# A change to a kernel

A Trainium2 kernel in Tile. Each change is traced through the code before it is run; then its result is given, and at the end why.

## The inputs

From the reference program:

~~~python
D_MODEL = 1024
BATCH = 1
SEQ = 1024
DEPTH = 1
HEAD_DIM = 64
NSA_HEADS = 8
NSA_KV = 2
NSA_REP = NSA_HEADS // NSA_KV
RWKV_HEADS = 8
NSA_WIDTH = NSA_HEADS * HEAD_DIM
RWKV_WIDTH = RWKV_HEADS * HEAD_DIM
MIX_WIDTH = NSA_WIDTH + RWKV_WIDTH
KV_WIDTH = NSA_KV * HEAD_DIM
ROPE_DIM = HEAD_DIM // 4
ROPE_THETA = 500000.0
CMP_BLOCK = 32
CMP_STRIDE = 16
CMP_HIDDEN = 256
SEL_BLOCK = 64
SEL_TOPK = 8
WINDOW = 512
Q_BLOCK = 128
DECAY_RANK = 64
ICLR_RANK = 64
RWKV_SHIFT_WIDTH = 3 * RWKV_WIDTH + DECAY_RANK + ICLR_RANK
IN_SIZES = (NSA_WIDTH, KV_WIDTH, KV_WIDTH, KV_WIDTH, KV_WIDTH, KV_WIDTH, KV_WIDTH,
            3 * NSA_HEADS, NSA_WIDTH, RWKV_SHIFT_WIDTH, RWKV_WIDTH)
IN_WIDTH = sum(IN_SIZES)
SCALE = HEAD_DIM ** -0.5
RMS_EPS = 1e-6
GN_EPS = 64e-5
NEG_INF = -1e30
FORCE_BONUS = 1e3
kernel_name = "hymba_nsa_rwkv7_hybrid"
_drawn_inputs = setup_inputs
def setup_inputs(seed: int = 0) -> dict:
    key = jax.random.key(seed)
    ks = jax.random.split(key, 24)
    f32 = jnp.float32
    def nrm(k, shape, scale):
        return jax.random.normal(k, shape, f32) * scale
    L = DEPTH
    return {
        "x": nrm(ks[0], (BATCH, SEQ, D_MODEL), 1.0),
        "norm_g": 1.0 + nrm(ks[1], (L, D_MODEL), 0.05),
        "w_in": nrm(ks[2], (L, D_MODEL, IN_WIDTH), D_MODEL ** -0.5),
        "cmp_pos_k": nrm(ks[3], (L, CMP_BLOCK, HEAD_DIM), 0.1),
        "cmp_w1_k": nrm(ks[4], (L, CMP_BLOCK * HEAD_DIM, CMP_HIDDEN), (CMP_BLOCK * HEAD_DIM) ** -0.5),
        "cmp_w2_k": nrm(ks[5], (L, CMP_HIDDEN, HEAD_DIM), CMP_HIDDEN ** -0.5),
        "cmp_pos_v": nrm(ks[6], (L, CMP_BLOCK, HEAD_DIM), 0.1),
        "cmp_w1_v": nrm(ks[7], (L, CMP_BLOCK * HEAD_DIM, CMP_HIDDEN), (CMP_BLOCK * HEAD_DIM) ** -0.5),
        "cmp_w2_v": nrm(ks[8], (L, CMP_HIDDEN, HEAD_DIM), CMP_HIDDEN ** -0.5),
        "shift_mu": jax.random.uniform(ks[9], (L, RWKV_SHIFT_WIDTH), f32),
        "decay_w0": jax.random.uniform(ks[10], (L, RWKV_WIDTH), f32, -4.0, 1.0),
        "decay_up": nrm(ks[11], (L, DECAY_RANK, RWKV_WIDTH), 0.1 * DECAY_RANK ** -0.5),
        "iclr_a0": nrm(ks[12], (L, RWKV_WIDTH), 0.5),
        "iclr_up": nrm(ks[13], (L, ICLR_RANK, RWKV_WIDTH), 0.5 * ICLR_RANK ** -0.5),
        "k_k": 0.85 + nrm(ks[14], (L, RWKV_WIDTH), 0.05),
        "k_a": 1.0 + nrm(ks[15], (L, RWKV_WIDTH), 0.05),
        "r_k": nrm(ks[16], (L, RWKV_WIDTH), 0.1),
        "gn_w": 1.0 + nrm(ks[17], (L, RWKV_WIDTH), 0.05),
        "gn_b": nrm(ks[18], (L, RWKV_WIDTH), 0.02),
        "w_out": nrm(ks[19], (L, MIX_WIDTH, D_MODEL), MIX_WIDTH ** -0.5),
        "final_g": 1.0 + nrm(ks[20], (D_MODEL,), 0.05),
    }
def setup_inputs(seed=0):
    import zlib
    import numpy as np
    out = dict(_drawn_inputs(seed))
    spreads = {}
    factors = {'cmp_pos_k': 8.0,
     'cmp_w1_k': 3.713,
     'cmp_w2_k': 3.753,
     'cmp_pos_v': 6.011,
     'decay_up': 8.0,
     'k_k': 6.378,
     'k_a': 2.952,
     'gn_w': 3.099,
     'gn_b': 7.681}
    for name, (base, spread) in spreads.items():
        noise = np.random.default_rng([zlib.crc32(name.encode()), seed]).standard_normal(out[name].shape)
        drawn = base * np.exp(spread * noise) if base else spread * noise
        out[name] = __import__('jax').numpy.asarray(drawn.astype(out[name].dtype))
    for name, factor in factors.items():
        out[name] = (out[name] * factor).astype(out[name].dtype)
    return out
~~~

## The kernel

This version passes the check below. Parts that the changes do not touch are left out, as marked.

~~~python
import math
from contextlib import ExitStack
import numpy as np
import concourse.bass as bass
import concourse.tile as tile
from concourse import mybir
from concourse.masks import make_identity
FT = mybir.dt.float32
FR = mybir.dt.float32r
BF = mybir.dt.bfloat16
I32 = mybir.dt.int32
AF = mybir.ActivationFunctionType
OP = mybir.AluOpType
# ... lines 14 to 16 left out
S = 1024
D = 1024
# ... lines 19 to 23 left out
def shape_constants():
# ... lines 25 to 28 left out
    inv = f32(500000.0) ** (-np.arange(half, dtype=f32) / f32(half))
# ... lines 30 to 63 left out
def trunk_kernel(ctx, tc, x, norm_g, w_in, cmp_pos_k, cmp_w1_k, cmp_w2_k, cmp_pos_v, cmp_w1_v,
# ... lines 65 to 67 left out
    V, A, G, T = nc.vector, nc.scalar, nc.gpsimd, nc.tensor
    def plain(a):
        return a.bitcast(FT) if a.dtype == FR else a
    def dma(o, i):
        return nc.sync.dma_start(plain(o), plain(i))
# ... lines 73 to 75 left out
    def pool(stack, name, side=None, space=None, bufs=1):
        kw = dict(name=name, bufs=bufs, reuse_waits="tile")
# ... lines 78 to 81 left out
        return stack.enter_context(tc.tile_pool(**kw))
    const = ctx.enter_context(tc.tile_pool(name="const", bufs=1, side="left"))
    small = ctx.enter_context(tc.tile_pool(name="small", bufs=2, side="left"))
    dram = ctx.enter_context(tc.tile_pool(name="dram", bufs=1, space=DRAM))
    proj_stack, start_stack, rwkv_stack, elem_stack = (ExitStack() for _ in range(4))
    pj = pool(proj_stack, "pj", "left")
# ... lines 88 to 90 left out
    def st(dt=FT, name="st"):
        return pj.tile([128, 512], dt, tag="st", name=name, bufs=3)
    def mm(o, l, r, start=True, stop=True):
        return T.matmul(o, l, r, start=start, stop=stop)
# ... lines 95 to 155 left out
        V.tensor_scalar(ii, v.bitcast(I32), 1, None, op0=OP.arith_shift_right)
# ... lines 157 to 173 left out
    dQ = dram.tile([512, S], FT, name="dQ")
    dU = dram.tile([128, 3, 512], FR, name="dU")
    dG = dram.tile([2, 40, S], FR, name="dG")
    dQH = dram.tile([512, S], FR, name="dQH")
    dQL = dram.tile([512, S], FR, name="dQL")
    dKH = [dram.tile([128, S], FR, name=f"dKH{b}") for b in range(2)]
    dKL = [dram.tile([128, S], FR, name=f"dKL{b}") for b in range(2)]
    dKC = [dram.tile([128, S], FT, name=f"dKC{b}") for b in range(2)]
    dKF = [dram.tile([128, S], FT, name=f"dKF{b}") for b in range(2)]
# ... lines 183 to 190 left out
    wv = w_in.rearrange("l (k p) c -> p (l k) c", p=128)
    gt = const.tile([128, 8, 24], FT, name="gt")
    def start_stage():
        sp = pool(start_stack, "start", "right")
# ... lines 195 to 201 left out
        wh, wl = [], []
        raws = []
        for q in range(4):
            dma(xts[q + 1], xr[q + 1])
            raw = sp.tile([128, 2, 280], FT, name=f"vr{q}")
# ... lines 207 to 215 left out
        for raw in raws:
# ... lines 217 to 223 left out
        for t in range(8):
            xt = xts[t]
# ... lines 226 to 241 left out
            pv = p.rearrange("p (k t) -> p k t", t=128)
            A.activation(hh[half][:, :, o], pv, AF.Copy)
            V.tensor_tensor(hl[half][:, :, o], pv, hh[half][:, :, o].bitcast(FT), op=OP.subtract)
        for t in range(8):
            half, o = t // 4, slice((t % 4) * 128, (t % 4) * 128 + 128)
            if t == 5:
                prepare_constants(prow)
                G.tensor_copy(pair01, pair)
            p = psJ("pv")
            for k in range(8):
                a, b = hh[half][:, k, o], hl[half][:, k, o]
                mm(p[:, :280], a, wh[k], start=(k == 0), stop=False)
                mm(p[:, :280], b, wh[k], start=False, stop=False)
                mm(p[:, :280], a, wl[k], start=False, stop=(k == 7))
            vs_ = st()
            A.activation(vs_[:, 0:256], p[:, 0:256], AF.Copy)
# ... lines 258 to 260 left out
        V.tensor_scalar(gt, gt, 0.5, 0.5, op0=OP.mult, op1=OP.add)
        up = sp.tile([128, 3, 512], FR, name="up")
        for i in range(2):
            A.activation(up[:, i, :], ups[i], AF.Copy)
            r = slice(i * 64, i * 64 + 64)
            G.tensor_tensor(up[r, 2, :], ups[i][r], up[r, i, :].bitcast(FT), op=OP.subtract)
        dma(dU, up)
        ar_ = sp.tile([40, 2, S], FT, name="augr")
        dma(ar_, aug.rearrange("b p t -> p b t"))
# ... lines 270 to 291 stand in the diff
                for k in range(8):
                    wh, wl = (t[:, k % 4, :] for t in self.w[k // 4])
                    a, b = hh[half][:, k, :], hl[half][:, k, :]
                    mm(p, wh, a, start=(k == 0), stop=False)
                    yield
                    mm(p, wl, a, start=False, stop=False)
                    yield
                    mm(p, wh, b, start=False, stop=(k == 7))
                    if k == 7:
                        self.use(p, half)
# ... lines 302 to 320 stand in the diff
        def through(self, name):
            last = [g.name for g in self.groups].index(name)
            while self.at < last or (self.at == last and self.gen is not None):
                self.step(1)
    def shifted(i, outs):
        last = []
        def use(p, half):
            mt = pj.tile([128, 513], FT, tag="mt", name="mt", bufs=1)
            if half == 0:
                G.memset(mt[:, 0:1], 0.0)
            else:
                G.tensor_copy(mt[:, 0:1], last[0])
            A.activation(mt[:, 1:513], p, AF.Copy, scale=mu(i))
            if half == 0:
                last.append(small.tile([128, 1], FT, tag="last", name="last"))
                G.tensor_copy(last[0], mt[:, 512:513])
            V.scalar_tensor_tensor(outs[half], p, omm(i), mt[:, 0:512], op0=OP.mult, op1=OP.add)
        return use
    wS = pj.tile([128, S], FR, name="wS")
    aS = pj.tile([128, S], FR, name="aS")
    up_f = {}
    state = [None]
    HP = [slice(0, 64), slice(64, 128)]
    OP_ = [slice(64, 128), slice(0, 64)]
    def r2(name, bufs, shape=(128, 512), dt=FT):
        return rw.tile(list(shape), dt, tag=name, name=name, bufs=bufs)
    def e2(name, bufs, shape=(128, 512)):
        return re.tile(list(shape), FT, tag=name, name=name, bufs=bufs)
    def s2t():
        return e2("s2", 5)
    def psb1(tag, bufs=1):
        return lambda name: rps.tile([128, 512], FT, tag=tag, name=name, bufs=bufs)
    psE, psB, psN, psC, psY = psb1("E"), psb1("B", 2), psb1("N"), psb1("C"), psb1("Y")
    def v3(t, n=64):
        return t.rearrange("p (c t) -> p c t", t=n)
    FI = (slice(0, 256), slice(256, 512))
    def wkv_load(n):
        fp, qd = n // 4, n % 4
        ts_ = slice(qd * 256, qd * 256 + 256)
        rkv = [e2("mix" + "rkv"[i], 2) for i in range(3)]
        for i in range(3):
            dma(rkv[i].rearrange("p (f t) -> p f t", f=2),
                dM[i].rearrange("f p t -> p f t")[:, 2 * fp:2 * fp + 2, ts_])
        if qd == 0:
            up_f[fp] = rw.tile([128, 3, 256], FR, tag="up", name="up", bufs=1)
            dma(up_f[fp], dU[:, :, fp * 256:fp * 256 + 256])
        U[n] = dict(rkv=rkv)
    def wkv_elementwise(n):
        fp, qd = n // 4, n % 4
        r, k, v = U[n]["rkv"]
        hs = slice(qd * 256, qd * 256 + 256)
        up = up_f[fp]
        sq = s2t()
        for fi in range(2):
            A.activation(sq[:, FI[fi]], k[:, FI[fi]], AF.Square, scale=kkc(2 * fp + fi))
        p = psE("pss")
        for c in range(4):
# ... lines 378 to 383 stand in the diff
        p = psE("pw")
        for fi in range(2):
            fs = slice(fi * 128, fi * 128 + 128)
            mm(p[:, FI[fi]], up[:, 0, fs], wS[:, hs], stop=False)
            mm(p[:, FI[fi]], up[0:64, 2, fs], wS[0:64, hs], start=False)
        cum = s2t()
        for fi in range(2):
# ... lines 391 to 401 stand in the diff
            mm(p[:, FI[fi]], up[:, 1, fs], aS[:, hs], stop=False)
            mm(p[:, FI[fi]], up[64:128, 2, fs], aS[64:128, hs], start=False)
        th = s2t()
        for fi in range(2):
            A.activation(th[:, FI[fi]], p[:, FI[fi]], AF.Tanh, bias=ha0(2 * fp + fi), scale=0.5)
        yield
        pn = psE("pn")
        for c in range(4):
            T.transpose(pn[:, c * 128:(c + 1) * 128], rn[:, c * 128:(c + 1) * 128], ident)
        kkn = s2t()
        for fi in range(2):
            V.scalar_tensor_tensor(kkn[:, FI[fi]], k[:, FI[fi]], kkc(2 * fp + fi), pn[:, FI[fi]],
# ... lines 414 to 438 stand in the diff
        U[n].update(ar=ar, bk=bk, PC=PC, v=v, dg=dg)
        yield
        p = psE("pbon")
        mm(p, ones2, rk)
        sv = s2t()
        V.tensor_tensor(sv, p, v, op=OP.mult)
        dma(dS[n], sv)
        yield
    def wkv_products(n):
        u = U[n]
        ar, bk, v = u["ar"], u["bk"], u["v"]
        g = [r2(f"g{e}", 3, (128, 8, 2, 64)) for e in range(2)]
        cr = r2("cr", 1, (128, 8, 32))
        dA = dram.tile([2, 2, 8, 32, 32], FT, tag="dA", name="dA", bufs=2)
        dT = dram.tile([2, 2, 8, 32, 32], FT, tag="dT", name="dT", bufs=2)
        for q in range(2):
            p = [psB("pp"), psB("pp")]
            for c in range(4):
                for e in range(2):
                    l = bk[HP[e], q * 4 + c, e:e + 2, :].rearrange("p a t -> p (a t)")
                    mm(p[e][:, c * 128:(c + 1) * 128], l, ar[HP[e], q * 4 + c, :, :])
# ... lines 460 to 465 left out
        V.tensor_tensor(b2, b2, u["PC"].unsqueeze(2).to_broadcast([128, 8, 128]), op=OP.mult)
        b3 = bk[64:128, :, 2, :]
        G.tensor_tensor(b3, b3, u["PC"][64:128].unsqueeze(2).to_broadcast([64, 8, 64]), op=OP.mult)
# ... lines 469 to 479 left out
        tmp = r2("ltmp", 1, (128, 80))
        tt = r2("tt", 2, (128, 8, 64))
        yield
        for e in range(2):
            G.memset(tt[e * 64 + 32:e * 64 + 64, :, 0:32], 0.0)
        for j in range(31):
            m, n = j // 4 + 1, 31 - j
            tv = tmp[:, :m * n].rearrange("p (m n) -> p m n", n=n)
            G.tensor_tensor(tv, la[:, j:j + 1, j + 1:].to_broadcast([128, m, n]),
                            lt[:, :m, j:j + 1].to_broadcast([128, m, n]), op=OP.mult)
            G.tensor_tensor(lt[:, :m, j + 1:], lt[:, :m, j + 1:], tv, op=OP.add)
# ... lines 491 to 497 left out
                    dT[e, b].rearrange("c s t -> s c t"))
        u.update(g=g, tt=tt, cr=cr)
        yield
    def wkv_values(n):
        u = U[n]
# ... lines 503 to 508 stand in the diff
                T.transpose(p[e][:, c * 64:(c + 1) * 64],
                            bk[HP[e], c, e:e + 2, :].rearrange("p a t -> p (a t)"), ident[HP[e], HP[e]])
        for e in range(2):
            A.activation(bt[e].rearrange("p a b -> p (a b)"), p[e], AF.Copy)
        yield
        p = psB("pvt")
        for c in range(8):
            for e in range(2):
                mm(p[OP_[e], c * 64:(c + 1) * 64], v[HP[e], c * 64:(c + 1) * 64], center[HP[e], HP[e]])
        for e in range(2):
            A.activation(x1[e][OP_[e]].rearrange("p a b -> p (a b)"), p[OP_[e]], AF.Copy)
        u.update(x1=x1, bt=bt)
        yield
    def wkv_inverse(n):
        u = U[n]
        tt, cr = u["tt"], u["cr"]
        t11 = r2("t11", 1, (128, 8, 32))
        for e in range(2):
            rows = slice(e * 64, e * 64 + 32)
            V.transpose(t11[rows], tt[rows, :, 0:32])
        yield
        p = psN("px")
        for c in range(8):
            for e in range(2):
                rows, orow = slice(e * 64, e * 64 + 32), slice(e * 64 + 32, e * 64 + 64)
                mm(p[orow, c * 32:(c + 1) * 32], cr[rows, c, :], t11[rows, c, :])
        xs = t11
        for e in range(2):
            orow = slice(e * 64 + 32, e * 64 + 64)
            A.activation(xs[orow].rearrange("p a b -> p (a b)"), p[orow, :256], AF.Copy)
        yield
        p = psN("pt12")
        for c in range(8):
            for e in range(2):
                rows, orow = slice(e * 64, e * 64 + 32), slice(e * 64 + 32, e * 64 + 64)
                mm(p[rows, c * 32:(c + 1) * 32], xs[orow, c, :], tt[orow, c, 32:64])
        for e in range(2):
            rows = slice(e * 64, e * 64 + 32)
            V.tensor_copy(tt[rows, :, 32:64], p[rows, :256].rearrange("p (c t) -> p c t", t=32))
        yield
    def wkv_chain(n):
# ... lines 550 to 558 stand in the diff
            pc = psC("pc")
            pv = pc[:, 0:384].rearrange("p (f w) -> p f w", w=192)
            z = small.tile([128, 2, 64], FT, tag="z", name="z", bufs=1)
            sl = (c, 4 + c)
            for fi, e in pairs:
                mm(pv[HP[e], fi, 0:64], g[e][:, sl[fi], 0, :], x1[e][:, sl[fi], :])
            V.tensor_copy(z, pv[:, :, 0:64])
            for fi, e in pairs:
                o = slice(sl[fi] * 64, sl[fi] * 64 + 64)
                mm(py[HP[e], o], x1[e][HP[e], sl[fi], :], ar[HP[e], sl[fi], 1, :], start=(fi == 0),
                   stop=False)
            yield
            for fi, e in pairs:
                mm(pv[HP[e], fi, 64:128], tt[HP[e], sl[fi], :], z[HP[e], fi, :])
            to, at_ = (x1, c + 1) if c < 3 else (U[n + 1]["x1"], 0) if qd < 3 else (None, 0)
            if to:
                for fi, e in pairs:
                    mm(pv[HP[e], fi, 128:192], dg[HP[e], sl[fi], :], x1[e][HP[e], sl[fi], :],
                       start=(fi == 0), stop=False)
            V.tensor_copy(x1[0][HP[0], c:8:4, :], pv[HP[0], :, 64:128])
            A.activation(x1[1][HP[1], c:8:4, :], pv[HP[1], :, 64:128], AF.Copy)
            yield
            if to:
                for fi, e in pairs:
                    mm(pv[HP[e], fi, 128:192], bt[e][:, sl[fi], :], x1[e][:, sl[fi], :],
                       start=False, stop=(fi == 1))
                V.tensor_copy(to[0][HP[0], at_:8:4, :], pv[HP[0], :, 128:192])
                A.activation(to[1][HP[1], at_:8:4, :], pv[HP[1], :, 128:192], AF.Copy)
            for fi, e in pairs:
                o = slice(sl[fi] * 64, sl[fi] * 64 + 64)
                mm(py[HP[e], o], x1[e][:, sl[fi], :], g[e][:, sl[fi], 1, :], start=False,
                   stop=(fi == 1))
            if c == 3:
                sq, y = r2("nq", 1), r2("ny", 1)
                A.activation(sq, py, AF.Square)
                for fi in range(2):
                    A.activation(y[:, FI[fi]], py[:, FI[fi]], AF.Copy, scale=gnw(2 * fp + fi))
                u.update(sq=sq, y=y)
            yield
    def wkv_norm(n):
        u = U[n]
        fp, qd, sq, y = n // 4, n % 4, u["sq"], u["y"]
        p = psN("pvar")
        for c in range(4):
# ... lines 603 to 608 stand in the diff
        pn = psN("pyn")
        for c in range(4):
            T.transpose(pn[:, c * 128:(c + 1) * 128], rs[:, c * 128:(c + 1) * 128], ident)
        sv = r2("nq", 1)
        dma(sv, dS[n])
        V.tensor_tensor(y, y, pn, op=OP.mult)
        for fi in range(2):
            V.scalar_tensor_tensor(y[:, FI[fi]], y[:, FI[fi]], gnb(2 * fp + fi), sv[:, FI[fi]],
                                   op0=OP.add, op1=OP.add)
        dma(dY.rearrange("f p t -> p f t")[:, 2 * fp:2 * fp + 2, qd * 256:qd * 256 + 256],
            y.rearrange("p (f t) -> p f t", f=2))
        yield
    def silu2(dst):
        def use(p, half):
            o = st(name="silu")
            A.activation(o, p, AF.Tanh, scale=0.5)
            V.scalar_tensor_tensor(o, o, 1.0, p, op0=OP.add, op1=OP.mult)
            dma(dst[:, half * 512:half * 512 + 512], o)
        return use
    def split_out(scale, dfull, dh, dl, rows0):
        def use(p, half):
            hs = slice(half * 512, half * 512 + 512)
            a, ah, al = st(FT, "spa"), st(FR, "sph"), st(FR, "spl")
            A.activation(a, p, AF.Copy, scale=scale)
# ... lines 633 to 641 left out
    def rotate(n, srcs, dhs, dls):
        rows = 16 * n
        ct, sn = c4([128, S], FT, "ropc"), c4([128, S], FT, "rops")
        for i, tb in enumerate((ct, sn)):
            dma(tb[:rows], rope[i:i + 1].to_broadcast([n, 16, S]))
        a, w = c4([128, S], FT, "ropa"), c4([128, S], FT, "ropw")
        per = n // len(srcs)
        for i, sr in enumerate(srcs):
            v = sr.rearrange("(h d) t -> h d t", d=64)
            dma(a[i * per * 16:(i + 1) * per * 16], v[:, 0:16, :])
            for h in range(per):
                o = (i * per + h) * 16
                dma(w[o:o + 8], v[h, 8:16, :])
                dma(w[o + 8:o + 16], v[h, 0:8, :])
        yield
        G.tensor_tensor(a[:rows], a[:rows], ct[:rows], op=OP.mult)
        G.tensor_tensor(w[:rows], w[:rows], sn[:rows], op=OP.mult)
        yield
        G.tensor_tensor(a[:rows], a[:rows], w[:rows], op=OP.add)
        h_, l_ = c4([128, S], FR, "roph"), c4([128, S], FR, "ropl")
        G.tensor_copy(h_[:rows], a[:rows])
        yield
        G.tensor_tensor(l_[:rows], a[:rows], h_[:rows].bitcast(FT), op=OP.subtract)
        for i in range(len(srcs)):
            for d, t in ((dhs[i], h_), (dls[i], l_)):
                dma(d.rearrange("(h d) t -> h d t", d=64)[:, 0:16, :],
                    t[i * per * 16:(i + 1) * per * 16])
        yield
    def compress(b, w1, w2):
        kc = []
        for g in range(2):
            k2 = c4([128, S], FT, "kc2")
            dma(k2[0:64, :], dKC[b][g * 64:g * 64 + 64, :])
            dma(k2[64:128, 0:1023], dKC[b][g * 64:g * 64 + 64, 1:1024])
            kc.append(k2.rearrange("p (b s) -> p s b", s=16))
        w1v = w1.rearrange("l (u p) c -> p (l u) c", p=128)
        w2t = cp.tile([128, 2, 64], FT, tag="w2", name="w2", bufs=1)
        dma(w2t, w2.rearrange("l (n p) d -> p (l n) d", p=128))
        s2 = cp.tile([128, 2, 126], FT, tag="cs2", name="cs2", bufs=1)
        def load(q):
            wt = c4([128, 4, 256], FT, "w1")
            dma(wt, w1v[:, q * 4:q * 4 + 4, :])
            return wt
        def pick(q):
# ... lines 686 to 702 stand in the diff
            wt = ready.pop(0)
            for u in range(4):
                for n in range(2):
                    mm(p[:, n * 126:n * 126 + 126], wt[:, u, n * 128:(n + 1) * 128],
                       xt[:, u].rearrange("p g b -> p (g b)"), start=(q == 0 and u == 0 and n == 0),
# ... lines 708 to 715 stand in the diff
        V.scalar_tensor_tensor(s2, s2, 1.0, p2, op0=OP.add, op1=OP.mult)
        yield
        p = psE("pcm2")
        if b == 0:
            G.memset(kcD, 0.0)
            for n in range(2):
                for e in range(2):
                    mm(p[e * 64:e * 64 + 64, :126], w2t[:, n, :], s2[:, n, :], start=(n == 0),
                       stop=(n == 1))
            for e in range(2):
                es = slice(e * 64, e * 64 + 64)
                A.activation(kcD[es, :, e, 0:63], p[es, :126].rearrange("p (g b) -> p g b", g=2),
                             AF.Copy, scale=0.5)
        else:
            V.memset(vc, 0.0)
            for n in range(2):
                for g in range(2):
                    mm(p[g * 64:g * 64 + 63, :64], s2[:, n, g * 63:g * 63 + 63], w2t[:, n, :],
                       start=(n == 0), stop=(n == 1))
            for g in range(2):
                A.activation(vc[g * 64:g * 64 + 63, :], p[g * 64:g * 64 + 63, :64], AF.Copy, scale=0.5)
        yield
    K1, K2, vt = {}, {}, []
    def load_keys(b):
        for g in range(2):
            gs = slice(g * 64, g * 64 + 64)
            k1 = ka.tile([128, S], FR, name=f"k1{b}{g}")
# ... lines 743 to 745 left out
        for g in range(2):
            gs = slice(g * 64, g * 64 + 64)
            k2 = ka.tile([104, S], FR, name=f"k2{b}{g}")
# ... lines 749 to 755 left out
    def load_queries(i, n):
        L = {"n": n}
# ... lines 758 to 762 left out
        L["q1"] = aq.tile([128, 8, 128], FR, tag="q1", name="q1", bufs=2)
        dma(L["q1"][0:64], hv)
        dma(L["q1"][64:128], lv)
        for b in range(2):
            L["q2", b] = aq.tile([104, 8, 128], FR, tag="q2", name="q2", bufs=3)
            if n == 0:
                G.tensor_copy(L["q2", b][0:64], L["q1"][0:64].bitcast(FT))
            else:
                dma(L["q2", b][0:64], hv)
        return L
    def compressed(i, L):
        p = psM("pcs")
        mm(p, identb, cmb[:, i:i + 1, :].to_broadcast([128, 8, 64]), stop=False)
        for j in range(4):
            mm(p[:, j * 128:(j + 1) * 128], L["qt"][:, j, :],
# ... lines 778 to 781 left out
        V.tensor_reduce(m8, s8, axis=AX.X, op=OP.max)
        pe = h2("pc", 2, (128, 8, 64))
        V.tensor_tensor(pe, s8, m8.unsqueeze(2).to_broadcast([128, 8, 64]), op=OP.subtract)
        A.activation(pe, pe, AF.Exp)
        z8 = sm.tile([128, 8], FT, tag="z8", name="z8")
        V.tensor_reduce(z8, pe, axis=AX.X, op=OP.add)
        V.reciprocal(z8, z8)
        if i == 0:
            V.tensor_scalar(z8, z8, row31, None, op0=OP.mult)
        gv = gt[:, i, :].rearrange("p (h b) -> p h b", b=3)[:, :, 0]
        pw = h2("pc", 2, (128, 4, 2, 64))
        if i >= 4:
            V.tensor_tensor(pe, pe, z8.unsqueeze(2).to_broadcast([128, 8, 64]), op=OP.mult)
            sp = sm.tile([128, 2, 68], FT, tag="sp", name="sp")
            V.memset(sp[:, :, 0:4], 0.0)
            V.tensor_reduce(sp[:, :, 4:68], pe.rearrange("p (g r) c -> p g c r", g=2),
                            axis=AX.X, op=OP.add)
            a4 = sp[:, :, 4:68].rearrange("p g (j k) -> p g j k", k=4)
            b4 = sp[:, :, 0:64].rearrange("p g (j k) -> p g j k", k=4)
            im = sm.tile([128, 2, 16], FT, tag="im", name="im")
            hf_ = sm.tile([128, 2, 16], FT, tag="imh", name="imh")
            V.tensor_reduce(im, a4[:, :, :, 0:3], axis=AX.X, op=OP.add)
            V.tensor_tensor(hf_, a4[:, :, :, 3], b4[:, :, :, 3], op=OP.add)
            V.scalar_tensor_tensor(im, hf_, 0.5, im, op0=OP.mult, op1=OP.add)
            V.tensor_tensor(im, im, impb[:, (i - 4) * 16:(i - 3) * 16].unsqueeze(1)
                            .to_broadcast([128, 2, 16]), op=OP.add)
# ... lines 808 to 819 left out
        V.tensor_tensor(pw.rearrange("p r g c -> p g r c"), pe.rearrange("p (g r) c -> p g r c", g=2),
                        pg.rearrange("p (g r) -> p g r", g=2).unsqueeze(3)
                        .to_broadcast([128, 2, 4, 64]), op=OP.mult)
# ... lines 823 to 838 left out
    def row_max(i, b, L):
        k0 = span(i, b)
# ... lines 841 to 843 left out
        q1 = L["q1"]
# ... lines 845 to 880 left out
        V.tensor_tensor(L["q2", b][64:104], p[64:104, None, :128].to_broadcast([40, 8, 128]),
                        rowsel[64:104, :].unsqueeze(2).to_broadcast([40, 8, 128]), op=OP.mult)
        yield
    def row_max_pieces(i, b):
        k0 = span(i, b)
# ... lines 886 to 890 left out
    class Branch:
# ... lines 892 to 909 left out
        def values(self, kt):
            if kt == 0:
                self.po = psO("po")
            pr = self.pr.pop(kt)
            for g in range(2):
                mm(self.po[g * 64:g * 64 + 64, :], vt[self.b][:, self.k0 + kt, g * 64:g * 64 + 64],
                   pr[:, g * 512:(g + 1) * 512], start=(kt == 0), stop=(kt == self.nk - 1))
            if kt == 0:
                self.acc = pr
            else:
                s = a2("acc", 2, (128, 1024)) if kt == 1 else self.acc
                G.tensor_tensor(s, self.acc, pr, op=OP.add)
                self.acc = s
            if kt == self.nk - 1:
                self.ps = a2("pos", 1)
                A.activation(self.ps, self.po, AF.Copy)
# ... lines 926 to 963 left out
    def load_w_out():
        wn = w_out.rearrange("l (n x) c -> (l n) x c", x=512)
        for k in (4, 5, 6, 7, 0, 1, 2, 3):
            raw = f4([128, D], FT, "wor")
            if k < 4:
                for g in range(2):
                    r0 = g * 256 + k * 64
# ... lines 971 to 991 left out
        G.tensor_tensor(yr, yr, sr, op=OP.mult)
        A.activation(yr, yr, AF.Copy, scale=0.5)
        split_mix(i, 4, yr)
    def output(i, tags=(0, 0)):
        mh, ml = mix[i]
        xt = f4([128, D], FT, "xt")
# ... lines 998 to 1037 left out
    def g_wda():
        ts = [None, None]
        sh = shifted(12, ts)
        def use(p, half):
# ... lines 1042 to 1044 left out
            lo = st(FR)
            A.activation(t[0:64], t[0:64], AF.Tanh)
            for r, o, d in ((HP[0], HP[1], wS), (HP[1], HP[0], aS)):
                A.activation(d[r, hs], t[r], AF.Copy)
                V.tensor_tensor(lo[r], t[r], d[r, hs].bitcast(FT), op=OP.subtract)
                dma(d[o, hs], lo[r])
        return Group("wda", [(C_WD, 128, 0)], use)
    def g_gr(f):
        return Group(f"gr{f}", [(C_GR + f * 128, 128, 0)], silu2(dSR[f]))
    def g_kc(b):
        def use(p, half):
            a = st(name="kca")
            A.activation(a, p, AF.Copy)
            dma(dKC[b][:, half * 512:half * 512 + 512], a)
        return Group(f"kc{b}", [((C_KC, C_VC)[b], 128, 0)], use)
    def g_k(b):
        return Group(("ks", "kw")[b], [((C_KS, C_KW)[b], 128, 0)], split_out(1.0, dKF[b], dKH[b], dKL[b], 0))
    def g_q(r):
        return Group(f"q{r}", [(C_Q + r * 128, 128, 0)], split_out(0.125, dQ, dQH, dQL, r * 128))
    def g_gn(r):
        return Group(f"gn{r}", [(C_GN + r * 64, 64, 0), (C_GN + 256 + r * 64, 64, 64)], silu2(dSG[r]))
    groups = ([g_wda()] + [g_rkv(f, i) for f in range(4) for i in range(3)] + [g_kc(0), g_kc(1)]
              + [g_k(0), g_k(1)] + [g_q(r) for r in range(4)] + [g_gn(r) for r in range(4)]
# ... lines 1068 to 1074 stand in the diff
        with tc.high_priority(offset=100000):
            return next(gen, None)
    def whole(gen):
        with tc.high_priority(offset=100000):
            for _ in gen:
                pass
    def weave(n, sides, quota):
        chain = wkv_chain(n)
        for j in range(12):
            with tc.high_priority(offset=200000):
                next(chain)
            filler.step(quota // 2)
            for gen in sides.get(j, ()):
                piece(gen)
            filler.step(quota - quota // 2)
        whole(chain)
# ... lines 1091 to 1095 left out
    cmp_stack = ExitStack()
    def c4(shape, dt, name):
        return cp.tile(shape, dt, tag="c4", name=name, bufs=6)
    def load_masks():
        for h, (m, src) in enumerate(((maskb.rearrange("p a b -> p (a b)"), 0),
                                      (cmb.rearrange("p a b -> p (a b)"), L_CM))):
            lc = st(name="lc")
            dma(lc, late[:, src:src + 512])
            G.tensor_copy(m, lc)
    def open_keys():
        nonlocal cp
        elem_stack.close()
        cp = pool(cmp_stack, "cp", "right")
    cp = None
    filler.through("v1")
    wkv_load(0)
    wkv_load(1)
# ... lines 1113 to 1184 stand in the diff
    sm = pool(ctx, "sm", "right", bufs=2)
    ps = pool(ctx, "ps2", "right", PSUM)
    def psb(tag, bufs):
        return lambda name: ps.tile([128, 512], FT, tag=tag, name=name, bufs=bufs)
    psT, psS, psM = psb("T", 2), psb("S", 2), psb("M", 2)
    PEQ = {mybir.EngineType.PE}
    nmt = [[ka.tile([128, 104], FT, name=f"nm{b}{j}") for j in range(2)] for b in range(2)]
    for b in range(2):
        for j in range(2):
            G.memset(nmt[b][j][:, 0:96], 0.0)
# ... lines 1195 to 1197 left out
    G.memset(ones64, 1.0)
    keep = ka.tile([128, L_END - L_IMP], FT, name="keep")
    impb, row31, rowsel = keep[:, 0:64], keep[:, 64:65], keep[:, 65:73]
    aq_stack = ExitStack()
    aq = pool(aq_stack, "aq", "right")
    def h2(name, bufs, shape=(128, 512)):
        return aq.tile(list(shape), FT, tag=name, name=name, bufs=bufs)
    TILES = (1, 5, 4, 3, 6, 2, 7, 0)
    with tc.manual_schedule(engines=PEQ):
        L = load_queries(TILES[0], 0)
# ... lines 1208 to 1212 left out
        comp, rm0, rm1 = compressed(TILES[0], L), row_max(TILES[0], 0, L), row_max(TILES[0], 1, L)
        filler.step(36)
        for gen, n in ((comp, 10), (rm0, 5), (rm0, 5), (comp, 5), (rm0, 5), (rm0, 5), (comp, 5),
                       (rm1, 5), (rm1, 5), (rm1, 5), (rm1, 5), (rm0, 8), (rm1, 0)):
            next(gen)
            filler.step(n)
        for gen in (comp, rm0, rm1):
# ... lines 1220 to 1222 left out
    at = pool(ctx, "at", "left")
# ... lines 1224 to 1227 left out
        return pso.tile([128, 512], FT, tag="P", name=name, bufs=1)
    def a2(name, bufs, shape=(128, 512)):
        return at.tile(list(shape), FT, tag=name, name=name, bufs=bufs)
    def f4(shape, dt, name):
        return at.tile(shape, dt, tag="f4", name=name, bufs=2)
    def w4(shape, dt, name):
        return at.tile(shape, dt, tag="w4", name=name, bufs=16)
# ... lines 1235 to 1237 left out
    class Side:
        def __init__(self):
            self.pieces = []
        def add(self, gen, n, start=0.0, stop=1.0):
            for k in range(n):
                self.pieces.append((start + (stop - start) * (k + 0.5) / n, len(self.pieces), gen))
        def at(self, gen, steps, nk):
# ... lines 1245 to 1251 left out
    def run(br, side):
        for kt in range(br.nk):
            br.scores(kt)
            late_values.append((br, kt))
            side.emit((kt + 0.6) / br.nk)
            if len(late_values) > 1:
                u, k = late_values.pop(0)
                u.values(k)
            side.emit((kt + 1) / br.nk)
    before = None
    wout = load_w_out()
    with tc.manual_schedule(engines=PEQ):
        for n, i in enumerate(TILES):
# ... lines 1265 to 1268 left out
            for b in range(2):
                side = Side()
# ... lines 1271 to 1288 left out
            L = L1
# ... lines 1290 to 1302 left out
def kernel(**inputs):
# ... lines 1304 to 1308 left out
    for name in _INS + _CONST:
        a = np.ascontiguousarray(given[name])
        arrays[f"in_{name}_dram"] = a
        args.append(nc.dram_tensor(f"in_{name}_dram", a.shape, mybir.dt.from_np(a.dtype),
                                   kind="ExternalInput").ap())
    for i, (shape, dtype) in enumerate(_OUTS):
        dt = mybir.dt.from_np(np.dtype(dtype))
        args.append(nc.dram_tensor(f"out_{i}_dram", shape, dt, kind="ExternalOutput").ap())
# ... lines 1317 to 1321 left out
~~~

## The check

Each version is built for the chip and then run in the instruction-level simulator with its race detector on. The run must end, and the outputs must be finite and agree with the reference within bounds. A version can fail by a data race, a semaphore race, a deadlock, NaN or inf, wrong values, a read of memory that it has not written, or a refusal by the build. The simulator fills memory that was never written with NaN and refuses most reads of bytes that still belong to an earlier tile. Tile gives a tile its slot at its first write; tiles of one tag take their slots in the order in which the code first writes them, while other ready work may be reordered; a deadlock over slots is found when the kernel is built.

## Change 1, to the kernel above

~~~diff
--- before.py
+++ after.py
@@ -270,22 +270,20 @@
         ag = sp.tile([40, 2, S], FR, name="aug")
         A.activation(ag, ar_, AF.Copy)
         dma(dG.rearrange("b p t -> p b t"), ag)
-    def load_w(pieces, name, q):
-        ks = slice(4 * q, 4 * q + 4)
-        raw = pj.tile([128, 4, 128], FT, tag="wr", name=name + "r", bufs=1)
-        for src, n, dst in pieces:
-            dma(raw[:, :, dst:dst + n], wv[:, ks, src:src + n])
-        wh = pj.tile([128, 4, 128], FR, tag="wh", name=name + "h", bufs=3)
-        wl = pj.tile([128, 4, 128], FR, tag="wl", name=name + "l", bufs=3)
-        A.activation(wh, raw, AF.Copy)
-        V.tensor_tensor(wl, raw, wh.bitcast(FT), op=OP.subtract)
-        return wh, wl
     class Group:
         def __init__(self, name, pieces, use):
             self.name, self.pieces, self.use, self.w = name, pieces, use, []
-        def load(self, n):
-            while len(self.w) < n:
-                self.w.append(load_w(self.pieces, self.name, len(self.w)))
+        def fetch(self, q):
+            ks = slice(4 * q, 4 * q + 4)
+            self.raw = pj.tile([128, 4, 128], FT, tag="wr", name=self.name + "r", bufs=1)
+            for src, n, dst in self.pieces:
+                dma(self.raw[:, :, dst:dst + n], wv[:, ks, src:src + n])
+        def split(self):
+            wh = pj.tile([128, 4, 128], FR, tag="wh", name=self.name + "h", bufs=3)
+            wl = pj.tile([128, 4, 128], FR, tag="wl", name=self.name + "l", bufs=3)
+            A.activation(wh, self.raw, AF.Copy)
+            V.tensor_tensor(wl, self.raw, wh.bitcast(FT), op=OP.subtract)
+            self.w.append((wh, wl))
         def run(self):
             for half in range(2):
                 p = psJ("p_" + self.name)
@@ -302,19 +300,33 @@
                     yield
     class Filler:
         def __init__(self, groups):
-            self.groups, self.at, self.gen = groups, -1, None
+            self.groups, self.at, self.gen, self.i = groups, -1, None, 0
+        def weights(self):
+            if self.at + 1 == len(self.groups):
+                return
+            g = self.groups[self.at + 1]
+            if self.i == 2:
+                g.fetch(0)
+            elif self.i == 22:
+                g.split()
+                g.fetch(1)
+            elif self.i == 40:
+                g.split()
         def step(self, n):
             while n and self.at < len(self.groups):
                 if self.gen is None:
                     self.at += 1
                     if self.at == len(self.groups):
                         return
-                    self.groups[self.at].load(2)
-                    for g in self.groups[self.at + 1:self.at + 2]:
-                        g.load(1)
-                    self.gen = self.groups[self.at].run()
+                    if self.at == 0:
+                        for q in range(2):
+                            self.groups[0].fetch(q)
+                            self.groups[0].split()
+                    self.gen, self.i = self.groups[self.at].run(), 0
                 try:
                     next(self.gen)
+                    self.weights()
+                    self.i += 1
                     n -= 1
                 except StopIteration:
                     self.gen = None
@@ -378,6 +390,7 @@
             mm(p[:, 2 * c:2 * c + 2], sq[:, c * 128:(c + 1) * 128], mi[:, 0:128:64])
         ss = small.tile([128, 8], FT, tag="kss", name="kss")
         V.tensor_scalar(ss, p[:, :8], 1e-24, None, op0=OP.max)
+        yield
         rn = s2t()
         rsqrt(small, ss, 8, "krs", v3(rn))
         yield
@@ -391,11 +404,11 @@
             A.activation(cum[:, FI[fi]], p[:, FI[fi]], AF.Tanh, bias=hw0(2 * fp + fi), scale=0.5)
         V.tensor_scalar(cum, cum, -0.5 * DECAY, -0.5 * DECAY, op0=OP.mult, op1=OP.add)
         V.tensor_tensor_scan(cum, rst, cum, 0.0, op0=OP.mult, op1=OP.add)
+        yield
         P = s2t()
         A.activation(P, cum, AF.Exp)
         iP = s2t()
         A.activation(iP, cum, AF.Exp, scale=-1.0)
-        yield
         p = psE("pa_")
         for fi in range(2):
             fs = slice(fi * 128, fi * 128 + 128)
@@ -414,25 +427,28 @@
                                    op0=OP.mult, op1=OP.mult)
         ar = r2("ar", 3, (128, 8, 2, 64))
         bk = e2("bk", 1, (128, 8, 3, 64))
-        kk3, P3, iP3, th3 = v3(kkn), v3(P), v3(iP), v3(th)
+        kk3, P3, iP3 = v3(kkn), v3(P), v3(iP)
         V.scalar_tensor_tensor(ar[:, :, 0, 1:], kk3[:, :, 1:], -1.0, P3[:, :, :63],
                                op0=OP.mult, op1=OP.mult)
         A.activation(ar[:, :, 0, 0:1], kk3[:, :, 0:1], AF.Copy, scale=-1.0)
+        G.tensor_tensor(ar[:, :, 1, :], v3(r), P3, op=OP.mult)
+        yield
+        th3 = v3(th)
         V.scalar_tensor_tensor(kkn, th, 1.0, kkn, op0=OP.add, op1=OP.mult)
         V.scalar_tensor_tensor(bk[:, :, 0, :], kk3, 0.5, iP3, op0=OP.mult, op1=OP.mult)
         for fi in range(2):
             V.tensor_scalar(th[:, FI[fi]], th[:, FI[fi]], ka2(2 * fp + fi), ka1(2 * fp + fi),
                             op0=OP.mult, op1=OP.add)
         G.tensor_tensor(th, th, k, op=OP.mult)
+        A.activation(bk[64:128, :, 2, :], bk[64:128, :, 0, :], AF.Copy)
+        yield
         V.tensor_tensor(bk[:, :, 1, :], th3, iP3, op=OP.mult)
-        A.activation(bk[64:128, :, 2, :], bk[64:128, :, 0, :], AF.Copy)
-        G.tensor_tensor(ar[:, :, 1, :], v3(r), P3, op=OP.mult)
+        PC = small.tile([128, 8], FT, tag="PC", name="PC", bufs=4)
+        V.tensor_copy(PC, P3[:, :, 63])
         rk = s2t()
         for fi in range(2):
             V.scalar_tensor_tensor(rk[:, FI[fi]], r[:, FI[fi]], rkc(2 * fp + fi), th[:, FI[fi]],
                                    op0=OP.mult, op1=OP.mult)
-        PC = small.tile([128, 8], FT, tag="PC", name="PC", bufs=4)
-        V.tensor_copy(PC, P3[:, :, 63])
         dg = r2("dg", 3, (128, 8, 64))
         G.tensor_tensor(dg, id2.unsqueeze(1).to_broadcast([128, 8, 64]),
                         PC.unsqueeze(2).to_broadcast([128, 8, 64]), op=OP.mult)
@@ -503,6 +519,9 @@
         bk, v = u["bk"], u["v"]
         x1 = [r2(f"x1{e}", 2, (128, 8, 64)) for e in range(2)]
         bt = [r2(f"bt{e}", 2, (128, 8, 64)) for e in range(2)]
+        if n % 4 == 0:
+            for e in range(2):
+                G.memset(x1[e][HP[e], 0:8:4, :], 0.0)
         p = [psB("pbt"), psB("pbt")]
         for c in range(8):
             for e in range(2):
@@ -550,9 +569,6 @@
         u = U[n]
         fp, qd = n // 4, n % 4
         g, x1, bt, tt, ar, dg = (u[k] for k in ("g", "x1", "bt", "tt", "ar", "dg"))
-        if qd == 0:
-            for e in range(2):
-                G.memset(x1[e][HP[e], 0:8:4, :], 0.0)
         py = psY("py")
         pairs = [(fi, e) for fi in range(2) for e in range(2)]
         for c in range(4):
@@ -603,6 +619,7 @@
             mm(p[:, 2 * c:2 * c + 2], sq[:, c * 128:(c + 1) * 128], mi[:, 0:128:64])
         vv = small.tile([128, 8], FT, tag="yss", name="yss")
         V.tensor_scalar(vv, p[:, :8], 1.0 / 64, 64e-5, op0=OP.mult, op1=OP.add)
+        yield
         rs = r2("nq", 1)
         rsqrt(small, vv, 8, "yrs", v3(rs))
         yield
@@ -686,17 +703,13 @@
             xt = cp.tile([128, 4, 2, 63], FT, tag="xc", name="xc", bufs=1)
             uh, o = q // 2, (q % 2) * 8
             pos = cols[:, 41 + 16 * b + 4 * q:45 + 16 * b + 4 * q]
-            for g in range(2):
-                V.tensor_tensor(xt[:, :, g, :], kc[g][:, o:o + 8:2, uh:uh + 63],
-                                pos.unsqueeze(2).to_broadcast([128, 4, 63]), op=OP.add)
+            for g, en in enumerate((V, G)):
+                en.tensor_tensor(xt[:, :, g, :], kc[g][:, o:o + 8:2, uh:uh + 63],
+                                 pos.unsqueeze(2).to_broadcast([128, 4, 63]), op=OP.add)
             return xt
-        yield
-        ready = [load(0)]
-        yield
-        ready.append(load(1))
+        ready = [load(q) for q in range(4)]
         yield
         xt = pick(0)
-        ready.append(load(2))
         yield
         p = psE("pcm")
         for q in range(4):
@@ -708,8 +721,6 @@
                        stop=(q == 3 and u == 3 and n == 1))
             if q < 3:
                 xt = pick(q + 1)
-                if q == 0:
-                    ready.append(load(3))
                 yield
         p2 = p[:, 0:252].rearrange("p (n c) -> p n c", n=2)
         A.activation(s2, p2, AF.Tanh, scale=0.5)
@@ -1068,7 +1079,7 @@
               + [g_gr(r) for r in range(4)])
     groups = {g.name: g for g in groups}
     filler = Filler([groups[n] for n in
-                     ("wda r0 r1 k0 k1 v0 v1 kc0 kc1 r2 k2 r3 k3 v2 v3 ks kw q0 q1 q2 q3 "
+                     ("wda r0 r1 k0 k1 v0 v1 r2 k2 r3 k3 v2 v3 kc0 kc1 ks kw q0 q1 q2 q3 "
                       "gn1 gn0 gn2 gn3 gr0 gr1 gr2 gr3").split()])
     U = {}
     def piece(gen):
@@ -1113,72 +1124,83 @@
     whole(wkv_elementwise(0))
     whole(wkv_products(0))
     whole(wkv_values(0))
-    filler.through("kc0")
+    filler.through("r2")
     whole(wkv_elementwise(1))
-    filler.through("kc1")
+    filler.through("k2")
     prod = wkv_products(1)
     whole(prod)
-    filler.through("r2")
+    filler.through("r3")
     whole(wkv_inverse(0))
-    filler.through("k2")
+    filler.through("k3")
     load_masks()
-    with tc.manual_schedule(engines={mybir.EngineType.PE, mybir.EngineType.Pool}):
+    E = mybir.EngineType
+    with tc.manual_schedule(engines={E.PE, E.Pool}):
         keys = []
+        nxt_elem = wkv_load(2) or wkv_elementwise(2)
+        def call(f):
+            f()
+            yield
         for n in range(8):
             sides = {}
             def side(gen, *steps):
                 for j in steps:
                     sides.setdefault(j, []).append(gen)
+            elem = nxt_elem
+            if n < 7:
+                side(wkv_values(n + 1), 0, 1)
+                inv = wkv_inverse(n + 1)
+            if n < 6:
+                side(elem, *((0, 1, 2, 3, 3, 4, 5, 8) if n == 0 else (0, 1, 2, 3, 4, 5, 8)))
+            if 0 < n < 7:
+                side(prod, 0, 1, 2, 3, 4, 5)
             if n > 0:
-                side(wkv_norm(n - 1), 0, 3)
-            if 0 < n < 7:
-                side(prod, 0, 1, 2, 3, 4, 5, 6)
+                side(wkv_norm(n - 1), 0, 2, 4)
+            if n < 6:
+                prod = wkv_products(n + 2)
+                side(prod, 6, 7, 7, 10, 11)
+            if n < 5:
+                def ahead(n=n):
+                    if n == 1:
+                        filler.through("v3")
+                    wkv_load(n + 3)
+                nxt_elem = wkv_elementwise(n + 3)
+                side(call(ahead), 6)
+                side(nxt_elem, 11)
             if n < 7:
-                side(wkv_values(n + 1), 0, 1, 1)
-                side(wkv_inverse(n + 1), 9, 10, 11)
-            if n < 6:
-                if n == 2:
-                    filler.through("v3")
-                wkv_load(n + 2)
-                elem = wkv_elementwise(n + 2)
-                prod = wkv_products(n + 2)
-                side(elem, 0, 1, 2, 3, 8)
-                side(prod, 6, 7, 7, 11)
+                side(inv, 9, 10, 11)
             if n == 6:
-                filler.through("q3")
-                def first():
-                    open_keys()
-                    keys.append(rotate(4, dKF, dKH, dKL))
-                    next(keys[0])
-                    keys.append(compress(0, cmp_w1_k, cmp_w2_k))
-                    next(keys[1])
-                    yield
+                side(call(open_keys), 1)
+                def comp(b, w1, w2):
+                    keys.append(compress(b, w1, w2))
+                    next(keys[-1])
+                def rot(*a):
+                    keys.append(rotate(*a))
+                    next(keys[-1])
                 def nxt(k):
-                    next(keys[k])
-                    yield
-                def new(g):
-                    keys.append(g)
-                    next(g)
-                    yield
-                side(first(), 1)
-                for k, j in ((0, 4), (0, 5), (1, 5), (0, 6), (1, 6), (1, 7), (1, 8), (1, 9), (1, 10),
-                             (1, 11)):
-                    side(nxt(k), j)
+                    side(call(lambda: next(keys[k])), j)
+                side(call(lambda: comp(0, cmp_w1_k, cmp_w2_k)), 1)
+                for j in (4, 6, 7, 8, 9, 10):
+                    nxt(0)
+                side(call(lambda: comp(1, cmp_w1_v, cmp_w2_v)), 9)
+                j = 11
+                nxt(1)
             if n == 7:
-                side(nxt(1), 0)
-                side(new(rotate(8, [dQ], [dQH], [dQL])), 0)
-                side(new(compress(1, cmp_w1_v, cmp_w2_v)), 1)
-                for k, j in ((3, 2), (2, 3), (3, 3), (2, 4), (3, 4), (2, 5), (3, 5), (3, 6), (3, 7),
-                             (3, 8), (3, 9)):
-                    side(nxt(k), j)
+                for j in (0, 1, 2, 3, 4):
+                    nxt(1)
+                side(call(lambda: rot(4, dKF, dKH, dKL)), 1)
+                for j in (5, 6, 7):
+                    nxt(2)
+                side(call(lambda: (filler.through("q3"), rot(8, [dQ], [dQH], [dQL]))), 4)
+                for j in (8, 9, 10):
+                    nxt(3)
             weave(n, sides, (7, 7, 7, 8, 8, 8, 7, 7)[n])
         for g in keys:
             assert next(g, None) is None
         norm = wkv_norm(7)
         next(norm)
-        filler.step(6)
         next(norm)
-        whole(norm)
+        filler.step(12)
+        next(norm)
     cmp_stack.close()
     rwkv_stack.close()
     ka = pool(ctx, "ka", "right")
~~~

### Trace

1. Hunks in order.
   - H1: `load_w` becomes `Group.fetch` and `Group.split` (tags wr bufs=1, wh and wl bufs=3).
   - H2: `Filler.weights` fires at `self.i` 2, 22 and 40.
   - H3 to H5: `wkv_elementwise` is cut into more segments (psE, tag s2, ar, bk, PC).
   - H6 and H7: the x1 memset moves from the chain to `wkv_values`.
   - H8: `wkv_norm` gains a yield (tag nq).
   - H9 and H10: `compress` takes four w1 loads at once (tag c4, bufs=6), and half of `pick` goes to Pool.
   - H11: the filler order changes.
   - H12: the side schedule for n=0..7 and the tail change.

2. Weights. One `run` yields 3 × 8 × 2 = 48 times, so `self.i` takes 0..47 and all three triggers fire. For wh, the current group holds two slots and the split at 22 takes the third. The split at 40 needs a fourth. The current `w[0]` is last read in half 1, k=3, step 24+11 = 35, which is before 40, so its release precedes the new write in code. The one wr slot is read by `split` before the next `fetch`. Group 0 loads its own pair, and the last group returns at `self.at + 1 == len(self.groups)`. Every group starts with two entries in `self.w`.

3. Filler order against readers. `through("k3")` leaves v2 one step in. Steps after n=0..5 are 85, 169, 253, 349, 445 and 541. v3 ends at 96, kc1 at 192, kw at 288 and q3 at 480. Does `compress(0)` at n=6, j=1 read `dKC[0]` too early? The filler is near 551 there, so kc0 has been written. `wkv_load(4)` runs at n=1, j=6, after `filler.through("v3")`.

4. Elementwise. It now has 8 segments. At n=0 the list holds 8 steps; afterwards there is one step at j=11 and seven in the next trip, again 8. `U[n].update` falls in segment 7, at j=5, and the products start at j=6. `th3`, `PC` and `rk` are each written before use, and bk row 1 is written after `G.tensor_tensor(th, th, k, ...)`. The single bk slot is rewritten in segment 6 (j=4), after the values step at j=0 read the old one. The one `up` slot is reloaded for unit 4 at n=1, j=6, while unit 3 last reads `up` at j=2. Mix slots: the load of n+3 at j=6 reuses unit n+1's, whose v was read at j=1.

5. x1 memset. `G.memset(x1[e][HP[e], 0:8:4, :], 0.0)` is emitted in values(0) and values(4), ahead of the chain that reads those rows. values(4) reuses the slot of unit 2, whose chain ended one trip earlier. The other values write touches only `OP_[e]` rows, so the zeros stay.

6. Norm and products. Norm's three segments sit at 0, 2 and 4; `rs` is read by the transposes before `sv` takes the single nq slot, and the chain's next `sq` comes at j=11. Products have 11 steps, as before (5+6 against 4+7), and inverse reads `tt` from j=9. Some products lines are left out, so the exact step that writes `cr` is not settled here.

7. Compress counts. Segments: loads, pick(0), q0, q1, q2, q3 with tanh, pcm2, which makes 7. keys[0] runs at n=6, j=1,4,6,7,8,9,10, also 7. keys[1] runs at n=6, j=9 and 11, then n=7, j=0..4: 7. No `next` inside `call` meets StopIteration. Tag w2 has one slot and comp1's DMA is written at j=9 while comp0 still reads at j=10; does that block? The later comp0 matmuls need nothing from comp1, so the DMA merely waits. At j=9 comp0's q3 is emitted before comp1's six c4 tiles, which therefore find all six slots released in code order.

8. Rotate timing at n=7. keys[2] is rotate K: loads at j=1, then segments at 5, 6, 7. keys[3] is rotate Q: loads at j=4, then segments at 8, 9, 10. Each has 4 yields, which matches. Both draw on `tag="c4"`, `bufs=6`, and each rotation has six tiles: ct, sn, a, w, then h_ and l_.

9. Run the slots. At j=1 K's four tiles may wait for comp1's w1 and kc tiles, which are freed by comp1 work at j=1..3 that needs nothing from K. So after comp1: K.ct, K.sn, K.a, K.w take 4 of 6. At j=4, Q.ct and Q.sn take slots 5 and 6. Q.a is next in first-write order and waits for K.ct, freed by K's first multiply at j=5. Q.w waits for K.sn, freed by the second multiply at j=5. Now the six are K.a, K.w, Q.ct, Q.sn, Q.a, Q.w.

10. At j=6 `G.tensor_tensor(a[:rows], a[:rows], w[:rows], op=OP.add)` frees K.w and `G.tensor_copy(h_[:rows], a[:rows])` puts K.h_ there. The six are K.a, K.h_, Q.ct, Q.sn, Q.a, Q.w. At j=7 the first write of K.l_ is `G.tensor_tensor(l_[:rows], a[:rows], h_[:rows].bitcast(FT), op=OP.subtract)`. Which slot can it get? K.a and K.h_ are inputs of this very instruction, so neither is released before it. Q.ct and Q.a are read by Q's multiply at j=8, Q.sn and Q.w likewise, all on Pool.

11. Could Q's multiplies run first? The section is `tc.manual_schedule(engines={E.PE, E.Pool})`, which on its face keeps Pool in code order. Thus j=8 follows j=7, and l_ waits for a release behind itself. Could l_ claim a slot ahead of Q.a or Q.w? First writes of one tag go in code order, and Q's come at j=4. The cycle is closed. Before the change, rotate K ran at n=6 and was finished before rotate Q's loads at n=7, j=0, so the two sets of six never overlapped.

12. Remaining places. `nxt` picks up the current `side` and `j` through closures, as needed. `pick` on Pool reads and writes SBUF only, which is legal there. psE is held by one compress at a time. The tail advances norm(7) three times, which completes it.

13. Ranking: the c4 cycle at n=7, j=7 depends on no timing, since seven tiles need to live in six slots with Pool order fixed. It should be met when the kernel is built, ahead of any simulated value. No other printed fault was found; the residual doubt is whether the manual schedule pins Pool order strictly. The forecast is a deadlock over slots.

Verdict before the run: it deadlocks (chance of passing: 7 in 100).

### Result

The version deadlocked.

~~~text
DeadlockException: Deadlock detected!
Tile ropl_6362 (needed by I-6388, InstTensorTensor from kernel.py::681) is waiting for a slot of tag 'c4' of pool 'cp' (bufs=6); all of that tag's slots are held by ropa_6166, ropa_6300, ropc_6296, roph_6361, rops_6297, ropw_6301.
Tile sp_8055 (needed by I-8056, InstMemset from kernel.py::807) is waiting for a slot of tag 'sp' (without tag= or offset=, a tile's tag is its name) of pool 'sm' (bufs=2); all of that tag's slots are held by sp_6940, sp_7236.
Tile gr3r_6752 (needed by I-6753, InstDMACopy from kernel.py::72) is waiting for a slot of tag 'wr' of pool 'pj' (bufs=1); all of that tag's slots are held by gr3r_6690.
Tile gr3h_6748 (needed by I-6750, InstActivation from kernel.py::284) is waiting for a slot of tag 'wh' of pool 'pj' (bufs=3); all of that tag's slots are held by gr1h_6507, gr2h_6628, gr2h_6663.
If the tiles on a line above must be live at the same time, raise bufs= for their tag or give some of them another tag.
  line 1339, in kernel: with tile.TileContext(nc, schedule_with_timeline_sim=True) as tc:
~~~

## Trying a fix

Steps 9 to 11 found it: `ropl_6362` is K's `l_`; its inputs `ropa_6166` and `roph_6361` and Q's `ropa_6300`, `ropc_6296`, `rops_6297`, `ropw_6301` hold all six `c4` slots. Q's loads must follow K's last segment at j=7; j=5 or 6 still fills the tag.

~~~diff
--- before.py
+++ after.py
@@ -1191,5 +1191,5 @@
                 for j in (5, 6, 7):
                     nxt(2)
-                side(call(lambda: (filler.through("q3"), rot(8, [dQ], [dQH], [dQL]))), 4)
+                side(call(lambda: (filler.through("q3"), rot(8, [dQ], [dQH], [dQL]))), 7)
                 for j in (8, 9, 10):
                     nxt(3)
~~~

At j=7 `nxt(2)` is registered first, so K's `l_` is first written before Q's four loads. K's `ct`, `sn` and `w` are free by then, and the rest follow without Pool work of Q. Q's segments stay at 8, 9 and 10, and its index stays 3. No space is added. The other waiting tiles likely stood behind the stalled rotations; a race or wrong value hidden by the deadlock remains the main risk. Chance of passing: 83 in 100.

The patched version passed the check.

The run confirms that starting rotate Q at j=7, behind K's last segment, cures the fault for the check; the patched version was not run on a chip. The `sp`, `wr` and `wh` waits went without an edit of their own, so they hung on the first one. Given up is the place of Q's loads ahead of K's segments at j=5, 6 and 7. The printed code shows no other pair of rotations to mend. The other hunks passed together and are not proven singly.

## Why change 1 failed

The deciding rule comes from the stated check: first writes of one tag go in code order, so a tile written later in the code cannot claim a slot ahead of earlier ones, even when these are released only behind it. Before the change, rotate K wrote its last `c4` tile at n=6, j=6, and rotate Q wrote its first at n=7, j=0. That gap protected these lines.

On a chip. The build stops while the instructions are being ordered, so no program exists and nothing reaches a chip.

The trace in hindsight. The forecast of a deadlock was right, and steps 9 to 11 decided it. Step 9 is false in one count: "freed by comp1 work at j=1..3". Compress 1 runs q0 to q3 at n=7, j=0 to 3, so its first w1 tile is released by q0 at j=0, and the two kc tiles by `pick(3)` at j=2; the conclusion stands. Step 6 left one point on unprinted products lines, which did not matter here. The doubt in step 13, whether the manual schedule pins Pool order, is likely settled: the build stalled with Q's tiles still held, and the patched version, which moves only Q's start, passed. That pass also bears out step 2 on the weight slots.

To carry over. When a change interleaves two generators that draw on one slot tag, list the live tiles at every first write and check that no release needed for it must itself wait for that write, through an engine held to code order, the order of the tag's first writes, or the data. A release that merely stands later in the code is no fault: in step 9 Q's `a` waits at j=4 for K's multiply at j=5, which does not need it.
